# A change to a kernel

A Trainium2 kernel in Tile. Each change is traced through the code before it is run; then its result is given, and at the end why.

## The inputs

From the reference program:

~~~python
D_MODEL = 1024
BATCH = 1
SEQ = 256
DEPTH = 1
POOL_WIDTH = D_MODEL // 2
POOL_WINDOWS = (2, 4, 8, 16)
POOL_GROUPS = len(POOL_WINDOWS)
POOL_GC = POOL_WIDTH // POOL_GROUPS
HEAD_DIM = 64
ATTN_HEADS = (D_MODEL // 2) // HEAD_DIM
ATTN_WIDTH = ATTN_HEADS * HEAD_DIM
MOBA_BLOCK = 256
MOBA_TOPK = 3
QUERY_CHUNK = 64
ROPE_THETA = 500000.0
ROT_DIM = HEAD_DIM // 4
N_BRANCH = 2
IN_WIDTH = 2 * POOL_WIDTH + 4 * ATTN_WIDTH + N_BRANCH * D_MODEL
EPS = 1e-6
DEPTH_2 = 2
CHUNK = 64
Q_BLOCK = 128
N_HEADS_SB = 8
N_HEADS_DIFF = 4
N_HEADS_CHUNK = D_MODEL // HEAD_DIM
D_SB = N_HEADS_SB * HEAD_DIM
D_DIFF = N_HEADS_DIFF * 2 * HEAD_DIM
D_MIX = D_SB + D_DIFF
D_IN_EVEN = 3 * D_SB + 3 * D_DIFF
ROT_DIM_2 = HEAD_DIM // 4
LEFT_CHUNKS = 8
BAND = (LEFT_CHUNKS + 1) * CHUNK
REL_CLIP = 128
N_REL = 2 * REL_CLIP + 1
D_FF_DENSE = 2816
N_EXPERTS = 8
TOP_K = 2
D_FF_EXPERT = 3584
RMS_EPS = 1e-6
N_EVEN = (DEPTH_2 + 1) // 2
N_ODD = DEPTH_2 // 2
F32 = jnp.float32
DEPTH_3 = 2
def setup_inputs(seed=0):
    out = dict(first_inputs(seed))
    for name, value in second_inputs(seed + 1).items():
        if name != "x":
            out[name + "_2"] = value
    for name, value in third_inputs(seed + 2).items():
        if name != "x":
            out[name + "_3"] = value
    return out
def setup_inputs(seed=0):
    import zlib
    import numpy as np
    out = dict(_drawn_inputs(seed))
    spreads = {}
    factors = {'b_ada': 2.69,
     'ev_q_norm_2': 3.016,
     'od_attn_norm_2': 2.671,
     'od_q_norm_2': 3.609,
     'od_k_norm_2': 3.009,
     'nsa_pe_k_3': 64.0,
     'nsa_pe_v_3': 4.875,
     'norm_g_3': 3.029,
     'nsa_w_ck1_3': 4.294,
     'nsa_w_ck2_3': 4.076}
    for name, (base, spread) in spreads.items():
        noise = np.random.default_rng([zlib.crc32(name.encode()), seed]).standard_normal(out[name].shape)
        drawn = base * np.exp(spread * noise) if base else spread * noise
        out[name] = jnp.asarray(drawn.astype(out[name].dtype))
    for name, factor in factors.items():
        out[name] = (out[name] * factor).astype(out[name].dtype)
    return out
~~~

## The kernel

This version passes the check below. Parts that the changes do not touch are left out, as marked.

~~~python
import math
from collections import deque
from contextlib import ExitStack
import numpy as np
import concourse.bass as bass
import concourse.tile as tile
from concourse import mybir
F32 = mybir.dt.float32
F32R = mybir.dt.float32r
BF16 = mybir.dt.bfloat16
I32 = mybir.dt.int32
AF = mybir.ActivationFunctionType
ALU = mybir.AluOpType
AX = mybir.AxisListType.X
D = 1024
S = 256
EPS = 1e-6
N_RAW = 7
N_HL = 4
NEG = -1e30
ROWS = [("c", 8), ("b_ada", 24), ("g_final", 8), ("g_norm", 8), ("pool_scale", 4), ("ev_attn_norm_2", 8), ("ev_ffn_norm_2", 8),
        ("od_attn_norm_2", 8), ("od_ffn_norm_2", 8), ("norm_g_3", 16), ("od_q", 1), ("od_k", 1)]
VECS = ["ev_q_norm_2", "ev_k_norm_2", "ev_lambda_q1_2", "ev_lambda_k1_2", "ev_lambda_q2_2", "ev_lambda_k2_2", "ev_subln_2"]
N_ROWS = sum(n for _, n in ROWS)
def rope_cols(pos):
    inv = np.float32(500000.0) ** (-np.arange(0, 16, 2, dtype=np.float32) / np.float32(16))
    ang = pos.astype(np.float32)[:, None] * inv.astype(np.float32)[None, :]
    c, s = np.cos(ang).astype(np.float32), np.sin(ang).astype(np.float32)
    return np.concatenate([c, c], 1), np.concatenate([-s, s], 1)
def shape_constants():
    i = np.arange(128)
    p, f = i[:, None], i[None, :]
    neg = np.float32(NEG)
    z = np.float32(0)
    cst = [
        (p == f).astype(np.float32),
        np.where(p < f, z, neg),
        np.zeros((128, 128), np.float32),
        np.where(f <= p, z, -neg),
        np.zeros((128, 128), np.float32),
        np.where((p < 64) & (f >= 64), -neg, z),
        (p < f).astype(np.float32),
        -(p >= f).astype(np.float32),
        (p <= f).astype(np.float32),
        np.broadcast_to(f, (128, 128)).astype(np.float32),
    ]
    inv = (np.float32(500000.0) ** (-np.arange(0, 16, 2, dtype=np.float32) / np.float32(16))).astype(np.float32)
    cst.append(np.broadcast_to(np.tile(inv, 2)[None], (128, 16)))
    cst = np.ascontiguousarray(np.concatenate(cst, 1), dtype=np.float32)
    band = np.zeros((4, 256, 256), np.float32)
    t = np.arange(256)
    for g, w in enumerate((2, 4, 8, 16)):
        cnt = np.minimum(t + 1, w).astype(np.float32)
        inside = (t[:, None] <= t[None, :]) & (t[:, None] > t[None, :] - w)
        band[g] = np.where(inside, np.float32(1) / cnt[None, :], z) - np.eye(256, dtype=np.float32)
    b0 = band[:, :128, :].transpose(1, 0, 2).reshape(128, 1024)
    b1 = band[:, 128:, 128:].transpose(1, 0, 2).reshape(128, 512)
    band = np.ascontiguousarray(np.concatenate([b0, b1], 1))
    co, si = rope_cols(t)
    rope = np.stack([co, si], 1).reshape(2, 128, 2, 16).transpose(1, 0, 2, 3)
    cend = (i % 32) * 16 + 31
    cc, cs = rope_cols(cend)
    ropec = np.stack([cc, cs], 1)
    c32 = np.arange(32)
    valid = ((c32[None, :] * 16 + 31 <= t[:, None]) & (c32[None, :] < 15)).reshape(2, 128, 32).transpose(1, 0, 2)
    addm = np.where(valid, z, -neg)
    addm[:, :, 15:] = -2 * neg
    rope = np.concatenate([rope.reshape(128, 64), ropec.reshape(128, 32), valid.astype(np.float32).reshape(128, 64),
                           addm.reshape(128, 64)], 1)
    rope = np.ascontiguousarray(rope, dtype=np.float32)
    sel = np.zeros((128, 4, 128), np.float32)
    for g in range(4):
        for r in range(4):
            for c in range(32):
                sel[32 * g + c, g, 32 * r + c] = 1
    return {"cst": cst, "band": band, "rope": rope, "sel4": sel}
class K:
    def __init__(s, ctx, tc, A):
        s.tc, s.nc, s.A = tc, tc.nc, A
        nc = s.nc
        s.cp = ctx.enter_context(tc.tile_pool(name="consts", bufs=1))
        s.ring = ctx.enter_context(tc.tile_pool(name="ring", bufs=1))
        s.st = ctx.enter_context(tc.tile_pool(name="state", bufs=1))
        s.psp = ctx.enter_context(tc.tile_pool(name="psum", bufs=1, space=bass.MemoryType.PSUM))
        nc.scalar.preload_act_table_set("exp_and_others")
        s.nx = 0
        s.ahead = {}
# ... lines 88 to 93 stand in the diff
        v = lambda i: cst[:, i * 128:(i + 1) * 128]
        s.ident, s.strict, s.negtri, s.utri, s.iota = v(0), v(6), v(7), v(8), v(9)
        s.m_causal, s.m_chunk = cst[:, 256:512], cst[:, 512:768]
        rows = s.st.tile([128, 256], F32, tag="sq", name="rows", bufs=2)[:, 0:128]
        nc.sync.dma_start(out=rows[0:N_ROWS, :], in_=A["rows"])
        nc.scalar.dma_start(out=s.ident, in_=A["cst"][:, 0:128])
        s.ones = s.cp.tile([128, 128], F32, name="ones")
        nc.vector.memset(s.ones, 1.0)
        s.negones = s.cp.tile([128, 128], F32, name="negones")
        nc.vector.memset(s.negones, -1.0)
        p = s.ps("tp")
        nc.tensor.transpose(p[:, :N_ROWS], rows[:N_ROWS, :], s.ident[:N_ROWS, :N_ROWS])
        s.cs = s.cp.tile([128, 8, 2], F32R, name="cs")
        nc.vector.tensor_copy(s.cs[:, :, 0], p[:, :8])
        nc.vector.tensor_tensor(out=s.cs[:, :, 1], in0=p[:, :8], in1=s.cs[:, :, 0].bitcast(F32), op=ALU.subtract)
        cols = s.cp.tile([128, N_ROWS], F32, name="cols")
        nc.vector.tensor_copy(cols, p[:, :N_ROWS])
        s.col = {}
        r = 0
        for n, k in ROWS:
            s.col[n] = cols[:, r:r + k]
            r += k
        s.cst = cst
    def more_constants(s):
        nc = s.nc
        nc.sync.dma_start(out=s.cst[:, 128:], in_=s.A["cst"][:, 128:])
        cb = s.cp.tile([128, 4, 128], BF16, name="cb")
        nc.vector.tensor_copy(cb[:, 0:2], s.cst[:, :256].rearrange("p (a b) -> p a b", b=128))
        nc.vector.tensor_copy(cb[:, 2], s.strict)
        nc.vector.tensor_copy(cb[:, 3], s.ones)
        s.idb, s.m_strict, s.before, s.onesb = (cb[:, i] for i in range(4))
    def load_x(s):
        s.x0 = s.newx()
        x0 = s.A["x"].rearrange("a (t p) d -> p (a t) d", p=128)
        for t in range(2):
            s.nc.sync.dma_start(out=s.x0[:, t], in_=x0[:, t])
        return s.x0
    def ps(s, tag):
        return s.psp.tile([128, 512], F32, tag=tag, name="ps_" + tag, bufs={"mm": 4, "dn": 2, "tp": 2}[tag])
    def mm(s, out, lhsT, rhs, start=True, stop=True):
        s.nc.tensor.matmul(out, lhsT, rhs, start=start, stop=stop, skip_group_check=True)
    def newx(s):
        return s.st.tile([128, 2, D], F32, tag="x", name="x", bufs=2)
    def row(s, pool, ap, n, tag, bufs=1):
        t = pool.tile([128, n], F32, tag=tag, name=tag, bufs=bufs)
        s.nc.gpsimd.dma_start(out=t, in_=ap.partition_broadcast(128))
        return t
    def rsqrt(s, pool, a, n, scale, tag, pool_engine=False):
        v = s.nc.vector
        w = pool.tile([128, 4, n], F32, tag=tag, name=tag, bufs=2)
        b, y, q, h = (w[:, i] for i in range(4))
        v.tensor_scalar(b, a, scale, EPS, op0=ALU.mult, op1=ALU.add)
        v.tensor_scalar(y.bitcast(I32), b.bitcast(I32), 1, None, op0=ALU.arith_shift_right)
        v.tensor_scalar(y.bitcast(I32), y.bitcast(I32), -1, 0x5f3759df, op0=ALU.mult, op1=ALU.add)
        if pool_engine:
            v = s.nc.gpsimd
        v.tensor_scalar(h, b, -0.5, None, op0=ALU.mult)
        for _ in range(3):
            v.tensor_tensor(out=q, in0=y, in1=y, op=ALU.mult)
            v.tensor_tensor(out=q, in0=q, in1=h, op=ALU.mult)
            if pool_engine:
                v.tensor_scalar(q, q, 1.5, None, op0=ALU.add)
                v.tensor_tensor(out=y, in0=q, in1=y, op=ALU.mult)
# ... lines 157 to 173 stand in the diff
        out = []
# ... lines 175 to 188 stand in the diff
    def tok_src(s, W, kc, ch, c, w):
        return W[kc * 128:(kc + ch) * 128, c:c + w].rearrange("(k p) n -> p k n", p=128)
    def proj_tok(s, *a, **k):
        for _ in s.proj_tok_g(*a, **k):
            pass
    def proj_feat(s, *a, **k):
        for _ in s.proj_feat_g(*a, **k):
            pass
    def behind(s, *gens):
        s.bg.extend(gens)
    def fill(s, n):
        s.due += n
        while s.due >= 1 and s.bg:
            s.due -= 1
            if next(s.bg[0], s) is s:
                s.bg.popleft()
        if not s.bg:
            s.due = 0
    def flush(s):
        while s.bg:
            s.fill(1)
    def proj_tok_g(s, a, W, c0, n, evac, nt=2, after=None, tail=False):
        ah, al = a
        KC = W.shape[0] // 128
        for c in range(0, n, 512):
            w = min(512, n - c)
            ps = [s.ps("mm") for _ in range(nt)]
            last = tail and c + 512 >= n and KC <= 4
            got, n_ = [], 0
            for kc in range(0, KC, 4):
                ch = min(4, KC - kc)
                got += [(kc + k0, hi, lo) for k0, hi, lo in s.wload(s.tok_src(W, kc, ch, c0 + c, w), ch, w)]
                if last and kc + ch < KC:
                    continue
                for ts in ([(t,) for t in range(nt)] if last else [range(nt)]):
                    for k0, hi, lo in got:
                        ks = range(hi.shape[1])
                        for i, (x, y) in enumerate(((ah, hi), (al, hi), (ah, lo))):
                            for k in ks:
                                for t in ts:
                                    s.mm(ps[t][:, :w], x[:, k0 + k, t * 128:(t + 1) * 128], y[:, k],
                                         start=(k0 == 0 and i == 0 and k == 0),
                                         stop=(k0 + k == KC - 1 and i == 2))
                            n_ += len(ks)
                            if n_ % 4 == 0 and (k0 + k < KC - 1 or i < 2):
                                yield
                    if last:
                        evac(c, w, ts[0], ps[ts[0]][:, :w])
                        yield
                got = []
            if not last:
                for t in range(nt):
                    evac(c, w, t, ps[t][:, :w])
            if after is not None:
                after(c // 128, (c + w) // 128)
            yield
    def proj_feat_g(s, a, W, c0, n, evac):
        ah, al = a
        KC = W.shape[0] // 128
        w = 2048 // KC // 256 * 256
        f = 0
        for c in range(0, n, w):
            for b, hi, lo in s.wload(W[:, c0 + c:c0 + c + w].rearrange("(k p) n -> p k n", p=128), KC, w, by_col=True):
                for o in range(0, hi.shape[2], 128):
                    if f == 0:
                        ps = s.ps("mm").rearrange("p (f t) -> p f t", f=2)
                    for i, (x, y) in enumerate(((ah, hi), (al, hi), (ah, lo))):
# ... lines 256 to 262 left out
    def split(s, hi, lo, src):
        s.nc.scalar.activation(hi, src, AF.Copy)
        s.nc.vector.tensor_tensor(out=lo, in0=src, in1=hi.bitcast(F32), op=ALU.subtract)
    def hl(s, pool, shape, tag, bufs=1):
        tags = tag if isinstance(tag, list) else [tag + "h", tag + "l"]
        return [pool.tile(shape, F32R, tag=e, name=e, bufs=bufs) for e in tags]
    def to_T(s, pool, src, KC, tag, cols=None, shift=None, bufs=1):
        nc = s.nc
        h, l = s.hl(pool, [128, KC, 256], tag, bufs)
        for k in range(0, KC, 2):
            p = s.ps("tp").rearrange("p (f t) -> p f t", f=2)
            for f in range(2):
                for t in range(2):
                    nc.tensor.transpose(p[:, f, t * 128:(t + 1) * 128], src[:, t, (k + f) * 128:(k + f + 1) * 128],
                                        s.ident)
            if cols is None:
                s.split(h[:, k:k + 2], l[:, k:k + 2], p)
                continue
            for f in range(2):
                g = cols[:, k + f:k + f + 1]
                o = h[:, k + f]
                if shift is None:
# ... lines 285 to 293 left out
    def squares(s, x, ss, cols):
        for t in range(2):
            for i, (a, b) in enumerate(cols):
                q = s.st.tile([128, 512], BF16, tag="sq", name="sq", bufs=2)
                s.nc.scalar.activation(q[:, :b - a], x[:, t, a:b], AF.Square, accum_out=ss[:, t, a // 512:a // 512 + 1])
    def rstd(s, ss, pool_engine=False):
        t = s.st.tile([128, 2], F32, tag="ssum", name="ssum", bufs=2)
        s.nc.vector.tensor_tensor(out=t, in0=ss[:, :, 0], in1=ss[:, :, 1], op=ALU.add)
        return s.rsqrt(s.st, t, 2, 1.0 / D, "rs2", pool_engine)
# ... lines 303 to 310 left out
    def fill_T(s, h, x, k0, k1, cols=None, at=0):
        nc = s.nc
        for k in range(k0, k1, 2):
# ... lines 314 to 318 left out
            if cols is None:
# ... lines 320 to 347 left out
    def pairs_T(s, pool, src, n, tag, scale=None):
        o = pool.tile([128, n, 256], F32, tag=tag, name=tag)
        for k in range(0, n, 2):
            p = s.ps("tp").rearrange("p (f t) -> p f t", f=2)
            for f in range(2):
                for t in range(2):
                    s.nc.tensor.transpose(p[:, f, t * 128:(t + 1) * 128], src[:, t, (k + f) * 128:(k + f + 1) * 128],
                                          s.ident)
            if scale is not None:
# ... lines 357 to 360 left out
    def softmax(s, pool, q, k, sums, bias, negated=True, extra=()):
# ... lines 362 to 371 left out
        for t, (a, b) in enumerate(cut):
# ... lines 373 to 377 left out
        for t, (a, b) in enumerate(cut):
# ... lines 379 to 396 left out
    def qk_softmax_pv(s, pl, q, k, v, sums, bias, O, cc, negated=True, extra=()):
# ... lines 398 to 400 left out
    def scaled(s, out, O, ri):
        n = ri.shape[-1]
        s.nc.vector.tensor_tensor(out=out.rearrange("p (h d) -> p h d", h=n), in0=O.rearrange("p (h d) -> p h d", h=n),
                                  in1=ri[:, :, None].to_broadcast([128, n, O.shape[-1] // n]), op=ALU.mult)
    def causal(s):
        return s.m_causal[:, 128:256], s.m_causal
    def block1(s, x, _h, _close):
        nc, A = s.nc, s.A
        with s.tc.tile_pool(name="b1", bufs=1) as pl:
            Wada = A["w_ada"].rearrange("a k n -> (a k) n")
            def mod_rows(c):
                p = s.ps("mm")
                for i in range(2):
                    for k0, hi, lo in s.wload(s.tok_src(Wada, 4 * i, 4, c, 512), 4, 512):
                        for j, y in enumerate((hi, lo)):
                            for k in range(hi.shape[1]):
# ... lines 417 to 426 left out
            for half in range(2):
# ... lines 428 to 433 left out
                if half == 0:
# ... lines 435 to 438 left out
                    xn = pl.tile([128, 2, D], F32, tag="sq", name="xn")
                    nc.vector.tensor_scalar(xn[:, 0], x[:, 0], r[:, 0:1], None, op0=ALU.mult)
                    nc.scalar.activation(xn[:, 1], x[:, 1], AF.Copy, scale=r[:, 1:2])
            for half in range(2):
                with s.tc.high_priority():
                    pc = pcs[half]
                    hs = slice(half * 4, half * 4 + 4)
                    for j in range(2):
                        o = slice(j * 8 + half * 4, j * 8 + half * 4 + 4)
                        nc.vector.tensor_tensor(out=mod[:, o], in0=pc[:, 4 * j:4 * j + 4], in1=s.col["b_ada"][:, o], op=ALU.add)
                    nc.vector.scalar_tensor_tensor(out=G[:, hs], in0=mod[:, 8 + half * 4:12 + half * 4], scalar=1.0,
                                                   in1=s.col["g_norm"][:, hs], op0=ALU.add, op1=ALU.mult)
# ... lines 451 to 481 left out
            O = [s.ps("mm") for _ in range(2)]
# ... lines 483 to 509 left out
            nc.vector.tensor_scalar(psc, s.col["pool_scale"], 0.5, None, op0=ALU.mult)
# ... lines 511 to 528 left out
            gate = s.row(pl, A["b_ada"][0, 2048:3072], D, "v")
# ... lines 530 to 549 left out
            s.proj_feat(yp, A["w_pool_up"].rearrange("a k n -> (a k) n"), 0, D, ev_up(0))
            s.proj_feat(ya, A["w_attn_up"].rearrange("a k n -> (a k) n"), 0, D, ev_up2)
            gf = pl.tile([128, 8], F32, name="gf")
            nc.vector.tensor_tensor(out=gf, in0=s.col["g_final"], in1=s.col["ev_attn_norm_2"], op=ALU.mult)
            gr = s.row(pl, A["g_final"], D, "mb")
            xo = s.newx()
# ... lines 556 to 560 left out
            s.proj_tok(mg, A["w_out"].rearrange("a k n -> (a k) n"), 0, D, ev_out, after=blk, tail=True)
            r0 = cl()
            x1 = s.newx()
            ss1 = s.st.tile([128, 2, 2], F32, tag="ss", name="ss", bufs=2)
            for t in range(2):
                nc.vector.scalar_tensor_tensor(out=x1[:, t], in0=xo[:, t], scalar=r0[:, t:t + 1], in1=gr, op0=ALU.mult,
                                               op1=ALU.mult)
            s.squares(x1, ss1, [(0, 512), (512, 1024)])
            def close():
                r1 = s.rstd(ss1)
                r = s.st.tile([128, 2], F32, name="r01")
                nc.vector.tensor_tensor(out=r, in0=r0, in1=r1, op=ALU.mult)
# ... lines 573 to 577 left out
    def final_norm(s, pl, x, ss, g, tag="grow", bufs=1):
        gr = s.row(pl, g, D, tag, bufs)
        r = s.rstd(ss)
        xo = s.newx()
# ... lines 582 to 597 left out
    def sincos(s):
        nc, A = s.nc, s.A
        with s.tc.tile_pool(name="trig", bufs=1) as pl:
# ... lines 601 to 616 left out
            for bits in (8, 8, 8, 24):
                if bits < 24:
                    e = 2.0 ** (bits - 1 - math.floor(math.log2(rest)))
                    part = math.floor(rest * e) / e
                else:
                    part = float(np.float32(rest))
                rest -= part
                nc.vector.scalar_tensor_tensor(out=a, in0=k, scalar=-part, in1=a, op0=ALU.mult, op1=ALU.add)
# ... lines 625 to 633 left out
    def even_mixer(s, x, h, close):
        nc, A = s.nc, s.A
        s.nP = 4
        with s.tc.tile_pool(name="ev", bufs=1) as pl:
# ... lines 638 to 641 left out
            W = A["ev_w_in_2"].rearrange("a k n -> (a k) n")
# ... lines 643 to 647 left out
            s.proj_tok(h, W, 1536, 1536, ev_qkv)
# ... lines 649 to 673 left out
            def stick_qk(b):
                return s.proj_feat_g(h, W, b * 128, 256, lambda i, p: ev_qk(b + i, p))
            s.behind(s.proj_tok_g(h, W, 1024, 512, lambda c, w, t, p: nc.scalar.activation(
# ... lines 677 to 685 left out
            O = [s.ps("mm") for _ in range(2)]
            def stick(pi):
                po = s.ps("mm")
                for o in (0, 64):
# ... lines 690 to 706 left out
                    w = pl.tile([128, 512], F32, tag="th", name="W", bufs=2)[:, :384]
# ... lines 708 to 712 left out
            def diff(n):
# ... lines 714 to 722 left out
                for t, (a, b) in enumerate(((0, 128), (128, 384))):
# ... lines 724 to 748 left out
            xo = s.newx()
# ... lines 750 to 752 left out
            s.behind(s.proj_tok_g(odf, Wo[512:1024], 0, D, s.residual(x, xo)))
# ... lines 754 to 757 left out
            nh, blk, cl = s.open_norm(s.col["ev_ffn_norm_2"], xo)
            s.proj_tok(osb, Wo[0:512], 0, D, s.residual(xo, xo), after=blk, tail=True)
            return xo, nh, cl
    def dense_ffn(s, x, h, close):
        nc, A = s.nc, s.A
        with s.tc.tile_pool(name="ffn", bufs=1) as pl:
            R = s.row_of(pl, close(), "R")
            Rb = R[:, None, :].to_broadcast([128, 2, 256])
            Wg, Wu, Wd = (A[n].rearrange("a k n -> (a k) n") for n in ("ev_w_gate_2", "ev_w_up_2", "ev_w_down_2"))
            act = s.hl(pl, [128, 22, 256], "act")
            for c in range(0, 22, 2):
# ... lines 769 to 772 left out
                s.proj_feat(h, Wg, c * 128, 256, ev_gate)
# ... lines 774 to 777 left out
                s.proj_feat(h, Wu, c * 128, 256, ev_up)
            xo = s.newx()
            nh, blk, cl = s.open_norm(s.col["od_attn_norm_2"], xo)
            s.proj_tok(act, Wd, 0, D, s.residual(x, xo), after=blk)
            return xo, nh, cl
    def odd_mixer(s, x, h, close):
        nc, A = s.nc, s.A
        with s.tc.tile_pool(name="od", bufs=1) as pl:
            r = close()
            W = A["od_w_qkv_2"].rearrange("a k n -> (a k) n")
# ... lines 788 to 790 left out
            nc.vector.scalar_tensor_tensor(out=gk, in0=s.col["od_q"], scalar=0.125, in1=s.col["od_k"], op0=ALU.mult,
                                           op1=ALU.mult)
            on = pl.tile([128, 2, D], F32, name="on")
            sums = pl.tile([128, 2, 16], F32, name="sums")
            ri = pl.tile([128, 2, 16], F32, name="ri")
            def qk_g(qk, half):
                ev = lambda i: lambda c, w, t, p: nc.scalar.activation(qk[:, t, i], p, AF.Copy, scale=r[:, t:t + 1])
                return [s.proj_tok_g(h, W, i * D + half * 512, 512, ev(i)) for i in range(2)]
            def v_of(half):
                v = pl.tile([128, 2, 512], F32, tag="v", name="v", bufs=2)
                s.proj_tok(h, W, 2 * D + half * 512, 512,
                           lambda c, w, t, p: nc.scalar.activation(v[:, t], p, AF.Copy, scale=r[:, t:t + 1]))
                return v
            def biases(half):
                bias = pl.tile([128, 8, 256], F32, tag="bias", name="bias")
                nc.gpsimd.dma_start(out=bias, in_=bass.AP(tensor=F.tensor, offset=F.offset + half * 8 * 383,
# ... lines 807 to 810 left out
                O = [s.ps("mm") for _ in range(2)]
# ... lines 812 to 824 left out
            xo = s.newx()
# ... lines 826 to 848 left out
            T, after, cl = s.open_moe(pl, xo)
            s.proj_tok(oT, Wo[512:1024], 0, D, s.residual(xo, xo), after=after, tail=True)
            return xo, T, cl
    def open_moe(s, pl, xo):
        nc, A = s.nc, s.A
        gr = s.row(pl, A["od_ffn_norm_2"][0], D, "grow")
        rt = pl.tile([128, 8, 8], F32, name="rt")
        nc.gpsimd.dma_start(out=rt, in_=A["od_router_2"][0].rearrange("(k p) n -> p k n", p=128))
        T = s.hl(s.st, [128, 2, D], "h")
        ss = s.st.tile([128, 2, 2], F32, tag="ss", name="ss", bufs=2)
        pr = s.ps("dn")
        def after(k0, k1):
            cs = slice(k0 * 128, k1 * 128)
            xn = pl.tile([128, 2, 512], F32, tag="v", name="xn", bufs=2)
            for t in range(2):
                nc.vector.tensor_tensor(out=xn[:, t], in0=xo[:, t, cs], in1=gr[:, cs], op=ALU.mult)
                s.split(T[0][:, t, cs], T[1][:, t, cs], xn[:, t])
# ... lines 866 to 879 left out
        return T, after, lambda: (s.rstd(ss), pr)
    def fox(s, x, h, close):
        nc, A = s.nc, s.A
        with s.tc.tile_pool(name="fx", bufs=1) as pl:
# ... lines 884 to 888 left out
            W = A["fox_w_in_3"].rearrange("a k n -> (a k) n")
# ... lines 890 to 894 left out
            def gates():
                p = s.few(pl, h, W[:, 3072:3088], 16)
# ... lines 897 to 912 left out
                for i in range(3):
                    nc.vector.tensor_copy(oh[32 * i:32 * i + 16, :], s.ident[0:16, 0:16])
                    part = pl.tile([16, 256], BF16, tag="part", name="part", bufs=2)
                    nc.vector.tensor_copy(part, nct)
                    nc.vector.tensor_copy(c3[32 * i:32 * i + 16, :], part)
                    if i < 2:
                        nc.vector.tensor_tensor(out=nct, in0=nct, in1=part, op=ALU.subtract)
            qT = pl.tile([128, 8, 256], F32, name="qT")
            kT = pl.tile([128, 8, 256], F32, name="kT")
            v = pl.tile([128, 2, D], F32, name="v")
            y = pl.tile([128, 2, D], F32, name="y")
            zs = pl.tile([128, 2, D], F32, name="zs")
            sums = pl.tile([128, 2, 16], F32, name="sums")
            ri = pl.tile([128, 2, 16], F32, name="ri")
            def project(half):
# ... lines 928 to 932 left out
                return [s.proj_tok_g(h, W, 2 * D + half * 512, 512, lambda c, w, t, p: nc.scalar.activation(
                            v[:, t, hc], p, AF.Copy, scale=r[:, t:t + 1])),
                        s.proj_feat_g(h, W, half * 512, 512, to(qT, Rq)),
                        s.proj_feat_g(h, W, D + half * 512, 512, to(kT, R))]
# ... lines 937 to 942 left out
            for half in range(2):
                hc = slice(half * 512, half * 512 + 512)
                s.behind(*(project(1) if half == 0 else [s.gate_g(pl, h, W, 3088, zs, r)]))
                O = [s.ps("mm") for _ in range(2)]
# ... lines 947 to 961 left out
            return s.gated_out(pl, x, Wo, y, zs, s.col["norm_g_3"][:, 8:16], ("oa", "ob"))
    def few(s, pl, h, W, n):
        (_, hi, lo), = s.wload(W.rearrange("(k p) n -> p k n", p=128), 8, n)
        p = s.ps("tp")
        for i, (a, b) in enumerate(((h[0], hi), (h[1], hi), (h[0], lo))):
# ... lines 967 to 974 left out
    def gate_g(s, pl, h, W, c0, zs, r):
# ... lines 976 to 983 left out
        return s.proj_tok_g(h, W, c0, D, ev)
    def gated_out(s, pl, x, Wo, y, zs, cols, tags):
        nc = s.nc
        xo = s.newx()
        for half in range(2):
# ... lines 989 to 994 left out
            if half == 0:
                s.proj_tok(yT, Wo[0:512], 0, D, s.residual(x, xo))
        if cols is None:
# ... lines 998 to 1003 left out
        s.proj_tok(yT, Wo[512:1024], 0, D, s.residual(xo, xo), after=blk, tail=True)
        return xo, nh, cl
    def compress_g(s, pl, X, pe, w1, w2, out):
# ... lines 1007 to 1013 left out
        Lf = pl.tile([128, 2, D], F32, tag="zs", name="Lf").rearrange("p t d -> p (t d)")[:, 0:960].rearrange(
# ... lines 1015 to 1025 left out
        ph = s.ps("mm")
        for c in range(0, 16, 8):
            for k0, hi, lo in s.wload(w1[c * 128:(c + 8) * 128, :].rearrange("(k p) n -> p k n", p=128), 8, 256):
                for i, (a, b) in enumerate(((L[0], hi), (L[1], hi), (L[0], lo))):
# ... lines 1030 to 1046 left out
    def nsa(s, x, h, close):
        nc, A = s.nc, s.A
        with s.tc.tile_pool(name="ns", bufs=1) as pl:
# ... lines 1050 to 1052 left out
            W = A["nsa_w_in_3"].rearrange("a k n -> (a k) n")
# ... lines 1054 to 1061 left out
            def ev_kv(c, w, t, p):
                for i in range(2):
                    src = p[:, i * 256:(i + 1) * 256].rearrange("p (g d) -> p g d", d=64)[:, :, None, :]
                    o, src = dup[:, t, i], src.to_broadcast([128, 4, 2, 64])
                    if i:
                        nc.vector.tensor_scalar(o, src, r[:, t:t + 1], None, op0=ALU.mult)
                    else:
                        nc.scalar.activation(o, src, AF.Copy, scale=r[:, t:t + 1])
            s.proj_tok(h, W, D, 512, ev_kv)
# ... lines 1071 to 1082 left out
            kc, vc = (pl.tile([128, 2, 64], F32, name="c" + n) for n in "kv")
            q = pl.tile([128, 2, D], F32, name="q")
            kv = pl.tile([128, 2, 2, 512], F32, name="kv")
            s.behind(s.proj_tok_g(h, W, 0, D, lambda c, w, t, p: nc.scalar.activation(
                         q[:, t, c:c + w], p, AF.Copy, scale=rq[:, t:t + 1])),
                     s.proj_tok_g(h, W, 1536, 1024, lambda c, w, t, p: nc.scalar.activation(
                         kv[:, t, c // 512], p, AF.Copy, scale=r[:, t:t + 1])))
            s.fill(6)
            for n, X, o in zip("kv", Xs, (kc, vc)):
# ... lines 1092 to 1097 left out
            nc.vector.tensor_tensor(out=rt[:, 0], in0=kc[:, 0, 0:16], in1=tabc[:, 0], op=ALU.mult)
            nc.vector.tensor_tensor(out=rt[:, 1, 0:8], in0=kc[:, 0, 8:16], in1=tabc[:, 1, 0:8], op=ALU.mult)
            nc.vector.tensor_tensor(out=rt[:, 1, 8:16], in0=kc[:, 0, 0:8], in1=tabc[:, 1, 8:16], op=ALU.mult)
            nc.vector.tensor_tensor(out=kc[:, 0, 0:16], in0=rt[:, 0], in1=rt[:, 1], op=ALU.add)
            nc.vector.tensor_copy(kc[:, 1], kc[:, 0])
            p = s.ps("tp")
            nc.tensor.transpose(p[:, 0:128], kc.rearrange("p a d -> p (a d)"), s.ident)
# ... lines 1105 to 1109 left out
            zs = pl.tile([128, 2, D], F32, name="zs")
            gate = s.gate_g(pl, h, W, 2608, zs, r)
# ... lines 1112 to 1125 left out
            p = s.few(pl, h, W[:, 2560:2608], 48)
# ... lines 1127 to 1140 left out
            y = pl.tile([128, 2, D], F32, name="y")
            def compressed_g():
                for t in range(2):
                    ps = s.ps("mm")
# ... lines 1145 to 1158 left out
                                            op=ALU.mult)
                    yield
                    pt = s.ps("tp")
                    for g in range(4):
                        nc.tensor.transpose(pt[:, g * 128:(g + 1) * 128],
                                            Pc[:, 4 * g:4 * g + 4].rearrange("p h c -> p (h c)"), s.ident)
                    PcT = pl.tile([128, 4, 128], F32, tag="th", name="PcT", bufs=2)
                    nc.scalar.activation(PcT, pt.rearrange("p (g q) -> p g q", g=4), AF.Copy)
                    nc.vector.reciprocal(m[:, 2], m[:, 1])
                    nc.vector.tensor_tensor(out=m[:, 2], in0=m[:, 2], in1=g4[:, t, :, 0], op=ALU.mult)
                    yield
                    for half in range(2):
                        O = s.ps("mm")
                        for j in range(2):
                            g = half * 2 + j
                            s.mm(O[:, j * 256:j * 256 + 256], PcT[:, g], vb[:, g].rearrange("p r d -> p (r d)"))
                        s.scaled(y[:, t, half * 512:half * 512 + 512], O, m[:, 2, half * 8:half * 8 + 8])
                        yield
            sums = [pl.tile([128, 2, 16], F32, name=f"sums{b}") for b in range(2)]
            ri = [pl.tile([128, 2, 16], F32, name=f"ri{b}") for b in range(2)]
            s.bg.clear()
            s.behind(compressed_g())
            for half in range(2):
                for b in range(2):
                    O = [s.ps("mm") for _ in range(2)]
                    for j in range(8):
                        hd = half * 8 + j
                        o, pi, g = hd % 2 * 64, hd // 2, hd // 4
                        vcs = slice(g * 64, g * 64 + 64)
                        s.qk_softmax_pv(pl, qT[o:o + 64, pi], kTs[b][o:o + 64, g],
                                        (vs[b][:, 0, vcs], vs[b][:, 1, vcs]),
                                        [sums[b][:, t, hd:hd + 1] for t in range(2)], s.causal(), O,
                                        slice(j * 64, j * 64 + 64))
                        s.fill(1.6 if half == b == 0 else 0.5)
                    if half == b == 0:
                        s.flush()
                        s.behind(gate)
                    hh = slice(half * 8, half * 8 + 8)
                    nc.vector.reciprocal(ri[b][:, :, hh], sums[b][:, :, hh])
                    for t in range(2):
                        nc.vector.tensor_tensor(out=ri[b][:, t, hh], in0=ri[b][:, t, hh], in1=g4[:, t, hh, b + 1],
                                                op=ALU.mult)
                        tmp = pl.tile([128, 512], F32, tag="th", name="tmp", bufs=2)
                        s.scaled(tmp, O[t], ri[b][:, t, hh])
                        yy = y[:, t, half * 512:half * 512 + 512]
                        nc.gpsimd.tensor_tensor(out=yy, in0=yy, in1=tmp, op=ALU.add)
            s.flush()
            xo, _, ss = s.gated_out(pl, x, Wo, y, zs, None, ("q", "kv"))
            return s.final_norm(pl, xo, ss, A["final_g_3"][0] if A["final_g_3"].shape[0] == 1 else A["final_g_3"], "X",
                                2), None, None
    def moe(s, x, T, close):
# ... lines 1210 to 1215 stand in the diff
            io = s.iota[:, None, 0:8].to_broadcast([128, 2, 8])
            oh = pl.tile([128, 2, 2, 8], F32, name="oh")
            m = pl.tile([128, 2, 2], F32, name="mtop")
            w = pl.tile([128, 2, 8], F32, name="wtop")
            fi = pl.tile([128, 2], F32, name="fi")
            for j in range(2):
                nc.vector.tensor_reduce(out=m[:, j], in_=lg, axis=AX, op=ALU.max)
                mb = m[:, j, :, None].to_broadcast([128, 2, 8])
                nc.vector.tensor_tensor(out=w, in0=lg, in1=mb, op=ALU.is_lt)
                nc.vector.scalar_tensor_tensor(out=w, in0=w, scalar=16.0, in1=io, op0=ALU.mult, op1=ALU.add)
                nc.vector.tensor_reduce(out=fi, in_=w, axis=AX, op=ALU.min)
                nc.vector.tensor_tensor(out=oh[:, j], in0=io, in1=fi[:, :, None].to_broadcast([128, 2, 8]),
                                        op=ALU.is_equal)
                if j == 0:
                    nc.vector.scalar_tensor_tensor(out=lg, in0=oh[:, 0], scalar=NEG, in1=lg, op0=ALU.mult, op1=ALU.add)
            selt = pl.tile([128, 2, 8], BF16, name="selt")
            nc.vector.tensor_tensor(out=selt, in0=oh[:, 0], in1=oh[:, 1], op=ALU.add)
            pp = s.ps("mm")
            s.mm(pp[:, 0:16], s.before, selt.rearrange("p t e -> p (t e)"), stop=False)
            for t in range(2):
                s.mm(pp[:, 8 + 8 * t:24], s.onesb, selt[:, t, None, :].to_broadcast([128, 2 - t, 8]), start=False,
                     stop=t == 1)
            slot = pl.tile([128, 2, 8], F32, name="slot")
            nc.vector.scalar_tensor_tensor(out=slot, in0=pp[:, 0:16].rearrange("p (t e) -> p t e", t=2), scalar=1.0,
                                           in1=selt, op0=ALU.add, op1=ALU.mult)
            nc.vector.tensor_scalar(slot, slot, -1.0, None, op0=ALU.add)
            mc = pl.tile([128, 1], F32, name="mc")
            nc.vector.tensor_reduce(out=mc, in_=pp[:, 16:24], axis=AX, op=ALU.max)
            mi = pl.tile([1, 1], I32, name="mi")
            nc.vector.tensor_copy(mi, mc[0:1, :])
            gt = pl.tile([128, 2, 2], F32, name="gt")
            nc.vector.tensor_tensor(out=gt[:, 1], in0=m[:, 1], in1=m[:, 0], op=ALU.subtract)
            nc.scalar.activation(gt[:, 1], gt[:, 1], AF.Exp)
            s.tc.keep_in_program_order(nc.scalar.preload_act_table_set("silu_and_others"))
            nc.vector.tensor_scalar(gt[:, 0], gt[:, 1], 1.0, None, op0=ALU.add)
            nc.vector.reciprocal(gt[:, 0], gt[:, 0])
            nc.vector.tensor_tensor(out=gt[:, 1], in0=gt[:, 1], in1=gt[:, 0], op=ALU.mult)
            cr = pl.tile([128, 2, 8, 2], F32, name="cr")
            g_ = lambda j: gt[:, j, :, None].to_broadcast([128, 2, 8])
            nc.vector.tensor_tensor(out=cr[:, :, :, 0], in0=oh[:, 0], in1=g_(0), op=ALU.mult)
            nc.vector.tensor_tensor(out=w, in0=oh[:, 1], in1=g_(1), op=ALU.mult)
# ... lines 1257 to 1274 stand in the diff
        def gather(pair):
            Pe = pl.tile([128, 2, 256], F32R, tag="Pe", name="Pe")
            for e in range(2):
                for t in range(2):
                    nc.vector.tensor_scalar(Pe[:, t, e * 128:(e + 1) * 128], s.iota,
                                            slot[:, t, 2 * pair + e:2 * pair + e + 1], None, op0=ALU.is_equal)
            xg = s.hl(pl, [128, 8, 256], "xg")
            for k in range(0, 8, 2):
                for i in range(2):
                    p = s.ps("tp").rearrange("p (f t) -> p f t", f=2)
                    for f in range(2):
                        for t in range(2):
                            s.mm(p[:, f], T[i][:, t, (k + f) * 128:(k + f + 1) * 128], Pe[:, t], start=t == 0,
                                 stop=t == 1)
                    if i == 0:
                        nc.scalar.activation(xg[0][:, k:k + 2], p, AF.Copy)
                    else:
                        nc.vector.tensor_copy(xg[1][:, k:k + 2], p)
            Pf = Pe.bitcast(F32)
            pc = s.ps("tp")
            for e in range(2):
                for t in range(2):
                    s.mm(pc[:, 2 * e:2 * e + 2], Pf[:, t, e * 128:(e + 1) * 128], cr[:, t, 2 * pair + e],
                         start=t == 0, stop=t == 1)
            cw = pl.tile([128, 2, 2], F32, tag="cw", name="cw", bufs=2)
            nc.vector.tensor_copy(cw, pc[:, 0:4].rearrange("p (e c) -> p e c", e=2))
            PT = pl.tile([128, 2, 256], F32R, tag="PTe", name="PTe", bufs=2)
            p = s.ps("tp")
            for e in range(2):
                for t in range(2):
                    nc.tensor.transpose(p[:, e * 256 + t * 128:e * 256 + t * 128 + 128],
                                        Pf[:, t, e * 128:(e + 1) * 128], s.ident)
            nc.scalar.activation(PT, p.rearrange("p (e t) -> p e t", e=2), AF.Copy)
            return xg, cw, PT
        def gate_up(pair, e, c, xg, cw, act):
            ex = 2 * pair + e
            xe = [a[:, :, e * 128:e * 128 + 128] for a in xg]
            rs = cw[:, e, 1:2]
            sg = pl.tile([128, 512], F32, tag="sg", name="sg", bufs=2)
            s.proj_tok(xe, Wg[ex], c, 512, lambda c_, w, t, p: nc.scalar.activation(sg, p, AF.Silu, scale=rs), nt=1)
            def ev_up(c_, w, t, p):
                nc.vector.scalar_tensor_tensor(out=sg, in0=p, scalar=rs, in1=sg, op0=ALU.mult, op1=ALU.mult)
                pt = s.ps("tp")
                for f in range(4):
                    nc.tensor.transpose(pt[:, f * 128:(f + 1) * 128], sg[:, f * 128:(f + 1) * 128], s.ident)
                s.split(act[0], act[1], pt.rearrange("p (f t) -> p f t", f=4))
            s.proj_tok(xe, Wu[ex], c, 512, ev_up, nt=1)
        pend, pairs, out = deque(), {}, {}
        def down(pair, e, c, act):
            ex = 2 * pair + e
            _, cw, PT = pairs[pair]
            if c == 0:
                out["pd"] = [s.ps("dn") for _ in range(2)]
                if e == 0:
# ... lines 1329 to 1340 stand in the diff
                o = ys[0][:, e, j * 512:(j + 1) * 512]
                nc.scalar.activation(o, pd[j], AF.Copy, scale=cw[:, e, 0:1])
                nc.vector.scalar_tensor_tensor(out=ys[1][:, e, j * 512:(j + 1) * 512], in0=pd[j],
                                               scalar=cw[:, e, 0:1], in1=o.bitcast(F32), op0=ALU.mult,
                                               op1=ALU.subtract)
            if e == 1:
                out["late"] = PT, ys
        def scatter(PT, ys, blk=None):
            for j in range(2):
                for t in range(2):
                    p = s.ps("tp")
                    for e in range(2):
                        for i in range(2):
                            s.mm(p, PT[:, e, t * 128:(t + 1) * 128], ys[i][:, e, j * 512:(j + 1) * 512],
                                 start=(e == 0 and i == 0), stop=(e == 1 and i == 1))
                    xs = x[:, t, j * 512:(j + 1) * 512]
                    nc.vector.tensor_tensor(out=xs, in0=p, in1=xs, op=ALU.add)
                if blk is not None:
                    blk(4 * j, 4 * j + 4)
        pairs[0] = gather(0)
        for pair in range(4):
            for e in range(2):
                for c in range(0, 3584, 512):
                    act = s.hl(pl, [128, 4, 128], "act", 3)
                    gate_up(pair, e, c, *pairs[pair][:2], act)
                    pend.append((pair, e, c, act))
                    if "late" in out:
                        scatter(*out.pop("late"))
                    if len(pend) > 2:
                        if e == 1 and c == 3072 and pair < 3:
                            pairs[pair + 1] = gather(pair + 1)
                        down(*pend.popleft())
        while pend:
            down(*pend.popleft())
        if cols is None:
            scatter(*out["late"])
            return x, None, None
        nh, blk, cl = s.open_norm(cols, x)
        scatter(*out["late"], blk)
        return x, nh, cl
STAGES = ("b1", "ev", "ffn", "od", "moe", "fox", "nsa")
def body(ctx, tc, A, stages=STAGES):
    s = K(ctx, tc, A)
    s.constants()
    x = None
    if stages[0] != "b1":
        x = s.load_x()
        s.more_constants()
    if "ev" in stages and "b1" not in stages:
        s.sincos()
    h = close = None
    first = stages[0]
    if first == "moe":
        pl = ctx.enter_context(tc.tile_pool(name="mz", bufs=1))
# ... lines 1395 to 1397 left out
    elif first != "b1":
        c = {"ev": s.col["ev_attn_norm_2"], "ffn": s.col["ev_ffn_norm_2"], "od": s.col["od_attn_norm_2"],
             "fox": s.col["norm_g_3"][:, 0:8], "nsa": s.col["norm_g_3"][:, 8:16]}[first]
# ... lines 1401 to 1424 left out
def kernel(**inputs):
# ... lines 1426 to 1429 left out
    A = {n: nc.dram_tensor(n + "_dram", a.shape, mybir.dt.from_np(a.dtype), kind="ExternalInput").ap()
         for n, a in arrays.items()}
    A["out"] = nc.dram_tensor("out_0_dram", (1, S, D), F32, kind="ExternalOutput").ap()
# ... lines 1433 to 1437 left out
~~~

## The check

Each version is built for the chip and then run in the instruction-level simulator with its race detector on. The run must end, and the outputs must be finite and agree with the reference within bounds. A version can fail by a data race, a semaphore race, a deadlock, NaN or inf, wrong values, a read of memory that it has not written, or a refusal by the build. The simulator fills memory that was never written with NaN and refuses most reads of bytes that still belong to an earlier tile. Tile gives a tile its slot at its first write; tiles of one tag take their slots in the order in which the code first writes them, while other ready work may be reordered; a deadlock over slots is found when the kernel is built. The race detector takes semaphore waits and drains, with what follows from them, as order. Queue order serves between TensorE's matmuls and transposes, except in the row-tile case below; on another engine it does not order a compute instruction's write after an earlier compute instruction's read, whatever the distance. It also counts as data races, when nothing orders them, two engines on one PSUM bank and 32-partition quadrant, reads included; two matmuls from different row tiles of one tiling mode into one bank and quadrant; and two Pool instructions in which different Q7 cores both read or both write the same 16 partitions, the cores being counted from each operand's start partition. A wait on an engine's compute instruction covers its earlier compute instructions. Most reads of SBUF or PSUM bytes last written under another tensor's name are refused, padding included.

## Change 1, to the kernel above

~~~diff
--- before.py
+++ after.py
@@ -88,6 +88,7 @@
         s.bg, s.due = deque(), 0
         s.nP = 3
         s.spare = False
+        s.ready, s.slots = {}, deque([None])
     def constants(s):
         nc, A = s.nc, s.A
         cst = s.cp.tile([128, 1296], F32, name="cst")
@@ -157,17 +158,24 @@
             else:
                 v.scalar_tensor_tensor(out=y, in0=q, scalar=1.5, in1=y, op0=ALU.add, op1=ALU.mult)
         return y
-    def wraw(s, src, a, b, raw=None):
+    def wraw(s, src, a, b):
         key = (src.tensor.name, src.offset)
         if key in s.ahead:
             return s.ahead.pop(key)
-        raw = s.ring.tile([128, 2048], F32, tag="raw", name="raw", bufs=N_RAW) if raw is None else raw
+        slot = s.slots[0]
+        s.slots.rotate(-1)
+        raw = s.ring.tile([128, 2048], F32, tag="raw", name="raw", bufs=N_RAW) if slot is None else slot()
         v = raw[:, :a * b].rearrange("p (a b) -> p a b", a=a)
         s.nc.sync.dma_start(out=v, in_=src)
         return v
-    def prefetch(s, src, a, b, raw=None):
-        s.ahead[(src.tensor.name, src.offset)] = s.wraw(src, a, b, raw)
+    def prefetch(s, src, a, b):
+        s.ahead[(src.tensor.name, src.offset)] = s.wraw(src, a, b)
+    def presplit(s, src, a, b):
+        s.ready[(src.tensor.name, src.offset)] = s.wload(src, a, b)
     def wload(s, src, a, b, by_col=False):
+        key = (src.tensor.name, src.offset)
+        if key in s.ready:
+            return s.ready.pop(key)
         raw = None if s.spare else s.wraw(src, a, b)
         n = max(1, a * b // 1024)
         da, db = (a, b // n) if by_col else (a // n, b)
@@ -175,14 +183,13 @@
         for i in range(n):
             at = slice(i * db, i * db + db) if by_col else slice(i * da, i * da + da)
             cut = lambda z: z[:, :, at] if by_col else z[:, at]
-            v = lambda tag, dt: s.ring.tile([128, 1024], dt, tag=tag, name=tag, bufs=N_HL)[:, :da * db].rearrange(
-                "p (a b) -> p a b", a=da)
+            shape = lambda z: z[:, :da * db].rearrange("p (a b) -> p a b", a=da)
             if s.spare:
-                part = v("lo", F32)
+                part = shape(s.part())
                 s.nc.sync.dma_start(out=part, in_=cut(src))
             else:
                 part = cut(raw)
-            hi, lo = v("hi", F32R), v("lo", F32R)
+            hi, lo = (shape(s.ring.tile([128, 1024], F32R, tag=e, name=e, bufs=N_HL)) for e in ("hi", "lo"))
             s.split(hi, lo, part)
             out.append((at.start, hi, lo))
         return out
@@ -1210,6 +1217,10 @@
         nc, A = s.nc, s.A
         with s.tc.tile_pool(name="moe", bufs=1) as pl:
             r, pr = close()
+            more = lambda: pl.tile([128, 2048], F32, tag="more", name="more", bufs=2)
+            spare = lambda: s.newx().rearrange("p a b -> p (a b)")
+            s.slots = deque([spare] + [more] * 2 + [None] * N_RAW)
+            s.part = lambda: pl.tile([128, 1024], F32, tag="part", name="part")
             lg = pl.tile([128, 2, 8], F32, name="lg")
             for t in range(2):
                 nc.vector.tensor_scalar(lg[:, t], pr[:, t * 8:t * 8 + 8], r[:, t:t + 1], None, op0=ALU.mult)
@@ -1257,18 +1268,22 @@
             nc.vector.tensor_tensor(out=cr[:, :, :, 0], in0=cr[:, :, :, 0], in1=w, op=ALU.add)
             nc.vector.tensor_copy(cr[:, :, :, 1], r[:, :, None].to_broadcast([128, 2, 8]))
             Wg, Wu = A["od_we_gate_2"][0], A["od_we_up_2"][0]
-            first = [(W, c, kc) for c in range(0, 1024, 512) for W in (Wg, Wu) for kc in (0, 4)]
-            for i, (W, c, kc) in enumerate(first + [(Wg, 1024, 0)]):
-                s.prefetch(s.tok_src(W[0], kc, 4, c, 512), 4, 512, s.newx().rearrange("p a b -> p (a b)") if i == 0 else None)
+            first = [s.tok_src(W[0], kc, 4, c, 512) for c in range(0, 1536, 512) for W in (Wg, Wu) for kc in (0, 4)]
+            for i, src in enumerate(first[:10]):
+                s.prefetch(src, 4, 512)
+                if i == 0:
+                    s.presplit(src, 4, 512)
             most = nc.values_load(mi[0:1, 0:1], min_val=0, max_val=256,
                                   skip_runtime_bounds_check_because="a count of at most 256 tokens")
             with s.tc.If(most > 128):
-                keep, s.ahead, s.spare = s.ahead, {}, True
+                keep, s.ahead, s.ready, s.spare = (s.ahead, s.ready), {}, {}, True
                 slot2 = pl.tile([128, 2, 8], F32, name="slot2")
                 nc.vector.tensor_scalar(slot2, slot, -128.0, None, op0=ALU.add)
                 s.experts(pl, x, T, slot2, cr)
-                s.ahead, s.spare = keep, False
-            return s.experts(pl, x, T, slot, cr, s.col["norm_g_3"][:, 0:8])
+                (s.ahead, s.ready), s.spare = keep, False
+            done = s.experts(pl, x, T, slot, cr, s.col["norm_g_3"][:, 0:8])
+            s.slots = deque([None])
+            return done
     def experts(s, pl, x, T, slot, cr, cols=None):
         nc, A = s.nc, s.A
         Wg, Wu, Wd = (A[n][0] for n in ("od_we_gate_2", "od_we_up_2", "od_we_down_2"))
@@ -1329,12 +1344,12 @@
                     out["ys"] = s.hl(pl, [128, 2, D], "ys")
             pd, ys = out["pd"], out["ys"]
             for f in range(0, 4, 2):
-                r0 = c + f * 128
-                for k, hi, lo in s.wload(Wd[ex, r0:r0 + 256, :].rearrange("(k p) n -> p k n", p=128), 2, D):
+                b0 = c // 128 + f
+                for k, hi, lo in s.wload(Wd[ex, b0 * 128:b0 * 128 + 256, :].rearrange("(k p) n -> p k n", p=128), 2, D):
                     for i, (a, b) in enumerate(((act[0], hi), (act[1], hi), (act[0], lo))):
                         for j in range(2):
-                            s.mm(pd[j], a[:, f + k], b[:, 0, j * 512:(j + 1) * 512], start=(r0 + k == 0 and i == 0),
-                                 stop=(r0 + k == 3329 and i == 2))
+                            s.mm(pd[j], a[:, f + k], b[:, 0, j * 512:(j + 1) * 512], start=(b0 + k == 0 and i == 0),
+                                 stop=(b0 + k == 27 and i == 2))
             if c < 3072:
                 return
             for j in range(2):
~~~

### Trace

1. The diff, in order.
 - `__init__`: adds `s.ready` (dict) and `s.slots` (deque, initially one `None`).
 - `wraw`/`prefetch`: the `raw` argument goes. The destination comes from `s.slots[0]`, and the deque then rotates by one.
 - `presplit`, and a `ready` lookup in `wload`: stored results hold ring tiles `hi` and `lo`.
 - `wload`: spare-mode landing tile moves from tag `lo` to `s.part()`. `hi` and `lo` are allocated directly.
 - `moe`: tags `more` (2 x 8 KiB) and `part` (4 KiB) in the `moe` pool. Slots are one `x`, two `more`, seven `raw`. There are ten prefetches and one presplit. State is saved around the `If`, and slots are reset afterwards.
 - `down`: row offset `r0` becomes block index `b0`, with new start/stop tests.

2. Deque outside `moe`. With `deque([None])`, `s.slots[0]` is `None`, rotation of one element changes nothing, and the old `raw` tile is made. `s.ready` is empty there, so the lookup misses. Stages before `moe` are unchanged, and `s.slots = deque([None])` restores this before `return done`. That closes it.

3. Prefetch order. `first` has 3 x 2 x 2 = 12 sources and `first[:10]` takes Wg0, Wg4, Wu0, Wu4 for c=0 and c=512, then Wg0, Wg4 for c=1024.
 - i=0: `wraw` misses `ahead`, takes `spare` (an `x` tile) and rotates. `presplit` calls `wload`, which finds no `ready` key and calls `wraw`. That call pops `ahead` before touching the deque, so there is no second rotation.
 - i=1,2 take `more`; i=3..9 take seven `raw` tiles.
 - After ten rotations of a ten-element deque the head is `spare` again.

4. Do the prefetches fit before the `If`? Seven `raw` tiles against `N_RAW = 7`, two `more` against bufs=2, and one `x` beside the live `x`. The old code made nine prefetches, one in `newx` and eight in `raw`, against seven slots. The eighth `raw` there had to wait for a slot freed by a later read, whereas the new list needs no such wait. Every new prefetch has a slot, and the `x` one is released by the split.

5. Do the held split tiles starve the conditional block? `presplit` gives n = 2048 // 1024 = 2 parts, so two `hi` and two `lo` of `N_HL = 4` stay live until after the `If`. Inside, `gate_up` calls `proj_tok` with nt=1 and KC=8. At kc=0 `wload` takes two `hi` and two `lo`, the matmuls of `got` read them, and `got = []` follows. At kc=4 the next two are needed only after that. `tail` is false, so nothing accumulates across kc. `down` loads two parts and reads them as well. Peak demand is 2, free slots are 2.
 This relies on slots coming from whichever are free, not strict rotation. The kernel itself shows that: `O = [s.ps("mm") for _ in range(2)]` stays live while many other `mm` tiles cycle through the remaining two banks. No cycle forms.

6. Landing tile in spare mode. `part` has one buffer. The DMA writes it, `split` reads it on ScalarE and VectorE, and the second part's DMA waits for both. It never needs a `hi` or `lo` slot held by its own successor. Its 1024 fp32 elements match da*db: 4 x 512 parts give 2 x 512, and 2 x 1024 gives 1 x 1024. All elements read are written by the DMA. `shape` slices `[:, :da * db]`, as `v` did.

7. State around the `If`. The tuple assignment evaluates `(s.ahead, s.ready)` first, then sets fresh dicts and `spare=True`. Spare-mode `wload` therefore neither pops the held split tiles nor calls `wraw`, and the deque does not move. After the block both dicts return. The held tiles are written before the conditional and read after it, so their contents do not depend on the branch.

8. Consumption in the main `experts` call. c=0: Wg kc=0 has the same tensor name and offset as the presplit source and pops `ready`, a list of `(0, hi, lo)` and `(2, hi, lo)`, the format that `proj_tok_g` expects. The next nine loads pop `ahead` up to Wg kc=4 at c=1024. The first new `wraw` is Wu kc=0 at c=1024: slot `x`, then Wu kc=4 in `more`, then the first two `down` loads in `more` and `raw`. Nothing is left in `ahead` when the pool closes.

9. Repeated `newx` as a raw buffer. The live residual `x` occupies one slot for all of `moe`; `scatter` updates it in place. The other slot takes every tenth load. Each raw user is read by its `split` before the next `spare` tile, ten loads later. The DMA covers all 2048 elements, since 4 x 512 and 2 x 1024 both equal 2048. Could a stage tile be trapped? The `od` input is last read before `moe`, and fox's `newx` comes after the last raw read. The code writes the loads of the main `experts` call in consumption order, and each waits only for earlier consumers. No overwrite or cycle is found.

10. The presplit activation. `AF.Copy` follows the preload of `silu_and_others`. The Trainium skill page "ScalarE: Activation LUTs" says cheap functions such as copy are in every set, so the table serves it. The operands are SBUF tiles, the F32R output is the same form as before, and the VectorE subtract reads `hi` after ScalarE writes it with Tile's dependency.

11. `down` indices. For c=0, f=0: b0=0, rows 0:256, k=0 gives start true for i=0 only, once per bank `pd[0]`, `pd[1]`. For c=512, f=0: b0=4, rows 512:768, no start. Middle c=1536, f=2: b0=14, rows 1792:2048, as r0=1792. Last c=3072, f=2: b0=26, k=1 gives 27, rows 3328:3584, stop at i=2. The old test 3328+1=3329 selects the same matmul. Flags and addresses are identical.

12. Space, in bytes per partition, from printed tiles.
 - Ring: 7 x 8192 + 8 x 4096 = 90112.
 - Constants: 5184 + 512 + 512 + 64 + 416 + 1024 = 7712.
 - State: `x` 16384, `h` pair 16384, `sq` 2048, small ones about 250: about 35100.
 - `moe` pool: `more` 16384, `part` 4096, `xg` 16384, `Pe` 2048, `PTe` 4096, `sg` 4096, `act` 12288, `ys` 16384, small ones about 770: about 76550.
 - Total about 209470. The skill's SBUF page gives 224 - 16 = about 208 KiB usable, leaving about 3400. Constant or state tiles in left-out lines could take some of this; the printed lines show no overflow.

13. Weighing. No printed line gives a race, stale read, wrong index or cycle. The riskiest new access is the conditional block running with two `hi`/`lo` slots while the presplit pair is held; the two-part `wload` followed by `got = []` closes it. The residual risk is the space margin in step 12. The forecast is that the version passes.

Verdict before the run: it passes the check (chance of passing: 86 in 100).

### Result

The version deadlocked.

~~~text
DeadlockException: Deadlock detected!
Tile raw_16057 (needed by I-16058, InstDMACopy from kernel.py::169) is waiting for a slot of tag 'raw' (without tag= or offset=, a tile's tag is its name) of pool 'ring' (bufs=7); all of that tag's slots are held by raw_6384, raw_6386, raw_6388, raw_6390, raw_6392, raw_6394, raw_6396.
Tile x_16229 (needed by I-16230, InstDMACopy from kernel.py::169) is waiting for a slot of tag 'x' (without tag= or offset=, a tile's tag is its name) of pool 'state' (bufs=2); all of that tag's slots are held by x_15979, x_5196.
Tile hi_6483 (needed by I-6405, BassTileConditionalBlock from kernel.py::1278) is waiting for a slot of tag 'hi' (without tag= or offset=, a tile's tag is its name) of pool 'ring' (bufs=4); only 2 of that tag's slots are held (by hi_6372, hi_6376), but this control-flow block can't start until as many are free as its body uses.
Tile more_16001 (needed by I-16002, InstDMACopy from kernel.py::169) is waiting for a slot of tag 'more' (without tag= or offset=, a tile's tag is its name) of pool 'moe' (bufs=2); all of that tag's slots are held by more_6380, more_6382.
If the tiles on a line above must be live at the same time, raise bufs= for their tag or give some of them another tag.
  line 1448, in kernel: with tile.TileContext(nc) as tc:
~~~

## Trying a fix

The `BassTileConditionalBlock` needs `hi_6483`, but `hi_6372` and `hi_6376` hold two of the four `hi` slots. They are the two parts that `s.presplit(src, 4, 512)` splits before the `If` and the main `experts` call reads after it. Step 5 counted a peak of two, but the block waits for as many free slots as its body uses. Every `wload` in the body makes new `hi` and `lo` tiles, so the body spreads over all four. The block waits for the pair, and the pair's readers stand behind the block. The waits for `raw_16057`, `x_16229` and `more_16001` belong to later loads. The repair tried here limits the body to two `hi` and two `lo` tiles. Separate storage for the held pair would need 16384 bytes, against about 3400 left.

~~~diff
--- before.py
+++ after.py
@@ -173,4 +173,6 @@
     def presplit(s, src, a, b):
         s.ready[(src.tensor.name, src.offset)] = s.wload(src, a, b)
+    def hilo(s):
+        return [s.ring.tile([128, 1024], F32R, tag=e, name=e, bufs=N_HL) for e in ("hi", "lo")]
     def wload(s, src, a, b, by_col=False):
         key = (src.tensor.name, src.offset)
@@ -190,5 +192,5 @@
             else:
                 part = cut(raw)
-            hi, lo = (shape(s.ring.tile([128, 1024], F32R, tag=e, name=e, bufs=N_HL)) for e in ("hi", "lo"))
+            hi, lo = (shape(z) for z in (s.twins[i] if s.spare else s.hilo()))
             s.split(hi, lo, part)
             out.append((at.start, hi, lo))
@@ -1278,4 +1280,5 @@
             with s.tc.If(most > 128):
                 keep, s.ahead, s.ready, s.spare = (s.ahead, s.ready), {}, {}, True
+                s.twins = [s.hilo() for _ in range(2)]
                 slot2 = pl.tile([128, 2, 8], F32, name="slot2")
                 nc.vector.tensor_scalar(slot2, slot, -128.0, None, op0=ALU.add)
~~~

The body now owns two tiles per tag and rewrites them, so it needs two slots beside the held pair. Each spare `wload` gives two parts, and `proj_tok` and `down` trace all their matmuls before the next `wload`, so each rewrite follows the reads of the old weights in program order. No space is added. The risks are that the block's count is not the number of tiles, or that the unchanged space total or a later wait hides another fault. Chance of passing: 82 in 100.

The patched version passed the check.

The run confirms the fault and the repair: with two `hi` and two `lo` tiles of its own, the body can start beside the held pair. That the patched version was built also shows that its tiles fit, though not that the figures of step 12 are exact; it was not run on a chip. "The body spreads over all four" is unproven: the message shows only more than two. The patch cures the fault, but gives up any use of more than two tiles per tag in the body, and `s.twins[i]` serves at most two parts.

## Why change 1 failed

The deciding rule comes from the message: a control-flow block "can't start until as many are free as its body uses". The free slots are counted for the block as a whole, so a count made load by load in program order does not decide. A tile first written before the block, whose readers have to stand behind the block, keeps its slot from being free for the block.

Before the change nothing under tag `hi` or `lo` stood across the `If`. Only unsplit loads did, in `x` and `raw` tiles, and spare mode took neither tag.

On a chip. The build stops while the instructions are being ordered, so no program exists and nothing reaches a chip.

The trace in hindsight. Step 5 asked the right question and closed it wrongly: "Peak demand is 2, free slots are 2." It played the body load by load, as if each tile inside the `If` could take a slot when its own write came up. Its support, `O = [s.ps("mm") for _ in range(2)]`, shows only that straight-line code works around held slots and says nothing of a block entered as a whole.

The printed code showed the warning sign: the pair is made before `with s.tc.If(most > 128)` and popped after it, and the body's `wload` makes new tiles under the same two tags at each call. The patched version makes the count of step 5 true by construction, since the body has two tiles per tag and rewrites them.

Step 7 checked the contents of the held tiles across the block, not their slots, and step 13 rested on step 5.

To carry over. When a change keeps a tile live from before a Tile `If` to a reader after it, check whether the body allocates under the same tag, and whether the slots left cover all that the body uses. The block can't start until as many slots are free as its body uses, so a peak counted load by load inside the body does not show that it can start.
